# Moving the last channel tile of the 31-tap depthwise convolution from the Vector engine to GpSimd, with a scratch row in `dslots`

A Trainium2 kernel in raw Bass, reviewed for correctness before it was run.

## The reference

~~~python
import jax, jax.numpy as jnp
from jax import lax
import numpy as np
D_MODEL = 1024
BATCH = 1
SEQ = 512
DEPTH = 1
D_MIX = D_MODEL
GDN_HEADS = 4
GDN_DK = 128
GDN_DV = 128
GDN_QK = GDN_HEADS * GDN_DK
GDN_V = GDN_HEADS * GDN_DV
GDN_CONV = 4
GDN_CHUNK = 64
CF_CH = D_MIX - GDN_V
CF_KERNEL = 31
N_EXPERTS = 32
TOP_K = 4
D_FF = D_MODEL
SWIGLU_LIMIT = 7.0
SWIGLU_ALPHA = 1.702
MOE_BLOCK = 128
NORM_EPS = 1e-6
OFF_Q = 0
OFF_K = OFF_Q + GDN_QK
OFF_V = OFF_K + GDN_QK
OFF_Z = OFF_V + GDN_V
OFF_B = OFF_Z + GDN_V
OFF_A = OFF_B + GDN_HEADS
OFF_CF = OFF_A + GDN_HEADS
IN_COLS = OFF_CF + 2 * CF_CH
kernel_name = "hybrid_gdn_conformer_moe_block"
def _rmsnorm(x, w):
    xf = x.astype(jnp.float32)
    y = xf * lax.rsqrt(jnp.mean(xf * xf, axis=-1, keepdims=True) + NORM_EPS)
    return (y * w.astype(jnp.float32)).astype(x.dtype)
def _layernorm(x, w, b):
    xf = x.astype(jnp.float32)
    mu = jnp.mean(xf, axis=-1, keepdims=True)
    xc = xf - mu
    y = xc * lax.rsqrt(jnp.mean(xc * xc, axis=-1, keepdims=True) + NORM_EPS)
    return (y * w.astype(jnp.float32) + b.astype(jnp.float32)).astype(x.dtype)
def _gated_rmsnorm(o, w, z):
    of = o.astype(jnp.float32)
    y = of * lax.rsqrt(jnp.mean(of * of, axis=-1, keepdims=True) + NORM_EPS) * w.astype(jnp.float32)
    return (y * jax.nn.silu(z.astype(jnp.float32))).astype(z.dtype)
def _l2norm(t):
    return t * lax.rsqrt(jnp.sum(t * t, axis=-1, keepdims=True) + NORM_EPS)
def _causal_dwconv(x, w):
    width, ch = w.shape
    return lax.conv_general_dilated(
        x, w[:, None, :].astype(x.dtype), window_strides=(1,), padding=[(width - 1, 0)],
        dimension_numbers=("NWC", "WIO", "NWC"), feature_group_count=ch)
def _chunked_gated_delta_rule(q, k, v, g, beta):
    f32 = jnp.float32
    b, s, h, dk = q.shape
    dv = v.shape[-1]
    c = GDN_CHUNK
    n = s // c
    q = q.astype(f32) * (dk ** -0.5)
    k, v, g, beta = k.astype(f32), v.astype(f32), g.astype(f32), beta.astype(f32)
    def chunks(t):
        return t.reshape(b, n, c, h, -1).transpose(0, 3, 1, 2, 4)
    q, k, v = chunks(q), chunks(k), chunks(v)
    g = g.reshape(b, n, c, h).transpose(0, 3, 1, 2)
    beta = beta.reshape(b, n, c, h).transpose(0, 3, 1, 2)
    g = jnp.cumsum(g, axis=-1)
    causal = jnp.tril(jnp.ones((c, c), dtype=bool))
    strict = jnp.tril(jnp.ones((c, c), dtype=bool), k=-1)
    diff = g[..., :, None] - g[..., None, :]
    decay = jnp.exp(jnp.where(causal, diff, -jnp.inf))
    kb = k * beta[..., None]
    vb = v * beta[..., None]
    a_strict = jnp.where(strict, jnp.einsum("bhncd,bhnmd->bhncm", kb, k) * decay, 0.0)
    lower = jnp.eye(c, dtype=f32) + a_strict
    rhs = jnp.concatenate([vb, kb * jnp.exp(g)[..., None]], axis=-1)
    sol = lax.linalg.triangular_solve(lower, rhs, left_side=True, lower=True, unit_diagonal=True)
    u_val = sol[..., :dv]
    w_key = sol[..., dv:]
    intra = jnp.einsum("bhncd,bhnmd->bhncm", q, k) * decay
    q_dec = q * jnp.exp(g)[..., None]
    k_tail = k * jnp.exp(g[..., -1:] - g)[..., None]
    g_tot = jnp.exp(g[..., -1])
    xs = tuple(jnp.moveaxis(t, 2, 0) for t in (u_val, w_key, q_dec, k_tail, intra, g_tot))
    def step(state, inp):
        u_c, w_c, qd_c, kt_c, in_c, gt_c = inp
        v_new = u_c - jnp.einsum("bhcd,bhde->bhce", w_c, state)
        o_c = jnp.einsum("bhcd,bhde->bhce", qd_c, state) + jnp.einsum("bhcm,bhme->bhce", in_c, v_new)
        state = state * gt_c[..., None, None] + jnp.einsum("bhcd,bhce->bhde", kt_c, v_new)
        return state, o_c
    state0 = jnp.zeros((b, h, dk, dv), f32)
    _, o = lax.scan(step, state0, xs)
    return o.transpose(1, 0, 3, 2, 4).reshape(b, s, h, dv)
def _moe(xn, w_router, b_router, w_gate_up, b_gate_up, w_down, b_down):
    b, s, d = xn.shape
    t = b * s
    xt = xn.reshape(t, d)
    logits = (xt @ w_router + b_router).astype(jnp.float32)
    top_val, top_idx = lax.top_k(logits, TOP_K)
    gates = jax.nn.softmax(top_val, axis=-1)
    p = t * TOP_K
    e_flat = top_idx.reshape(p).astype(jnp.int32)
    tok_flat = jnp.arange(p, dtype=jnp.int32) // TOP_K
    g_flat = gates.reshape(p)
    order = jnp.argsort(e_flat)
    e_s, tok_s, g_s = e_flat[order], tok_flat[order], g_flat[order]
    counts = jnp.bincount(e_s, length=N_EXPERTS).astype(jnp.int32)
    padded = ((counts + MOE_BLOCK - 1) // MOE_BLOCK) * MOE_BLOCK
    start = jnp.cumsum(counts) - counts
    pend = jnp.cumsum(padded)
    pstart = pend - padded
    dest = pstart[e_s] + (jnp.arange(p, dtype=jnp.int32) - start[e_s])
    n_blocks = -(-p // MOE_BLOCK) + N_EXPERTS
    rows = n_blocks * MOE_BLOCK
    row_tok = jnp.full((rows,), t, jnp.int32).at[dest].set(tok_s)
    row_gate = jnp.zeros((rows,), jnp.float32).at[dest].set(g_s)
    blk_start = jnp.arange(n_blocks, dtype=jnp.int32) * MOE_BLOCK
    blk_exp = jnp.minimum(jnp.searchsorted(pend, blk_start, side="right"), N_EXPERTS - 1)
    x_pad = jnp.concatenate([xt, jnp.zeros((1, d), xt.dtype)], axis=0)
    xb = x_pad[row_tok].reshape(n_blocks, MOE_BLOCK, d)
    def expert_block(args):
        x_blk, e = args
        hid = x_blk @ w_gate_up[e] + b_gate_up[e]
        gate, up = hid[:, :D_FF], hid[:, D_FF:]
        gate = jnp.minimum(gate, SWIGLU_LIMIT)
        up = jnp.clip(up, -SWIGLU_LIMIT, SWIGLU_LIMIT)
        glu = gate * jax.nn.sigmoid(SWIGLU_ALPHA * gate)
        return ((up + 1.0) * glu) @ w_down[e] + b_down[e]
    yb = lax.map(expert_block, (xb, blk_exp))
    weighted = yb.reshape(rows, d).astype(jnp.float32) * row_gate[:, None]
    y = jax.ops.segment_sum(weighted, row_tok, num_segments=t + 1)[:t]
    return y.astype(xn.dtype).reshape(b, s, d)
def setup_inputs(seed: int = 0) -> dict:
    key = jax.random.key(seed)
    ks = jax.random.split(key, 20)
    f32 = jnp.float32
    nrm = lambda k, shape, sc: jax.random.normal(k, shape, f32) * sc
    return {
        "x": jax.random.normal(ks[0], (BATCH, SEQ, D_MODEL), f32),
        "attn_norm_w": 1.0 + nrm(ks[1], (DEPTH, D_MODEL), 0.02),
        "w_in": nrm(ks[2], (DEPTH, D_MODEL, IN_COLS), D_MODEL ** -0.5),
        "gdn_conv_w": nrm(ks[3], (DEPTH, GDN_CONV, 2 * GDN_QK + GDN_V), GDN_CONV ** -0.5),
        "gdn_a_log": jnp.log(jax.random.uniform(ks[4], (DEPTH, GDN_HEADS), f32, 1.0, 16.0)),
        "gdn_dt_bias": nrm(ks[5], (DEPTH, GDN_HEADS), 0.1),
        "gdn_norm_w": 1.0 + nrm(ks[6], (DEPTH, GDN_DV), 0.02),
        "cf_dw_w": nrm(ks[7], (DEPTH, CF_KERNEL, CF_CH), CF_KERNEL ** -0.5),
        "cf_dw_b": nrm(ks[8], (DEPTH, CF_CH), 0.02),
        "cf_ln_w": 1.0 + nrm(ks[9], (DEPTH, CF_CH), 0.02),
        "cf_ln_b": nrm(ks[10], (DEPTH, CF_CH), 0.02),
        "w_out": nrm(ks[11], (DEPTH, D_MIX, D_MODEL), D_MIX ** -0.5),
        "ffn_norm_w": 1.0 + nrm(ks[12], (DEPTH, D_MODEL), 0.02),
        "w_router": nrm(ks[13], (DEPTH, D_MODEL, N_EXPERTS), D_MODEL ** -0.5),
        "b_router": nrm(ks[14], (DEPTH, N_EXPERTS), 0.01),
        "w_gate_up": nrm(ks[15], (DEPTH, N_EXPERTS, D_MODEL, 2 * D_FF), D_MODEL ** -0.5),
        "b_gate_up": nrm(ks[16], (DEPTH, N_EXPERTS, 2 * D_FF), 0.02),
        "w_down": nrm(ks[17], (DEPTH, N_EXPERTS, D_FF, D_MODEL), D_FF ** -0.5),
        "b_down": nrm(ks[18], (DEPTH, N_EXPERTS, D_MODEL), 0.02),
        "final_norm_w": 1.0 + nrm(ks[19], (D_MODEL,), 0.02),
    }
def reference(x, attn_norm_w, w_in, gdn_conv_w, gdn_a_log, gdn_dt_bias, gdn_norm_w,
              cf_dw_w, cf_dw_b, cf_ln_w, cf_ln_b, w_out, ffn_norm_w, w_router, b_router,
              w_gate_up, b_gate_up, w_down, b_down, final_norm_w):
    b, s, _ = x.shape
    for l in range(DEPTH):
        h = _rmsnorm(x, attn_norm_w[l])
        proj = h @ w_in[l]
        qkv = jax.nn.silu(_causal_dwconv(proj[..., OFF_Q:OFF_Z], gdn_conv_w[l]))
        q = _l2norm(qkv[..., :GDN_QK].astype(jnp.float32).reshape(b, s, GDN_HEADS, GDN_DK))
        k = _l2norm(qkv[..., GDN_QK:2 * GDN_QK].astype(jnp.float32).reshape(b, s, GDN_HEADS, GDN_DK))
        v = qkv[..., 2 * GDN_QK:].reshape(b, s, GDN_HEADS, GDN_DV)
        z = proj[..., OFF_Z:OFF_B].reshape(b, s, GDN_HEADS, GDN_DV)
        beta = jax.nn.sigmoid(proj[..., OFF_B:OFF_A].astype(jnp.float32))
        g = -jnp.exp(gdn_a_log[l].astype(jnp.float32)) * jax.nn.softplus(
            proj[..., OFF_A:OFF_CF].astype(jnp.float32) + gdn_dt_bias[l].astype(jnp.float32))
        o = _chunked_gated_delta_rule(q, k, v, g, beta)
        out_a = _gated_rmsnorm(o, gdn_norm_w[l], z).reshape(b, s, GDN_V)
        cf = proj[..., OFF_CF:]
        u = cf[..., :CF_CH] * jax.nn.sigmoid(cf[..., CF_CH:])
        u = _causal_dwconv(u, cf_dw_w[l]) + cf_dw_b[l]
        u = jax.nn.silu(_layernorm(u, cf_ln_w[l], cf_ln_b[l]))
        mix = jnp.concatenate([out_a.astype(x.dtype), u.astype(x.dtype)], axis=-1)
        x = x + mix @ w_out[l]
        x = x + _moe(_rmsnorm(x, ffn_norm_w[l]), w_router[l], b_router[l],
                     w_gate_up[l], b_gate_up[l], w_down[l], b_down[l])
    return _rmsnorm(x, final_norm_w)
_drawn_inputs = setup_inputs
def setup_inputs(seed=0):
    import zlib
    import numpy as np
    out = dict(_drawn_inputs(seed))
    spreads = {}
    factors = {'gdn_dt_bias': 4.383, 'b_gate_up': 5.714, 'b_down': 6.606, 'final_norm_w': 2.831}
    for name, (base, spread) in spreads.items():
        noise = np.random.default_rng([zlib.crc32(name.encode()), seed]).standard_normal(out[name].shape)
        drawn = base * np.exp(spread * noise) if base else spread * noise
        out[name] = __import__('jax').numpy.asarray(drawn.astype(out[name].dtype))
    for name, factor in factors.items():
        out[name] = (out[name] * factor).astype(out[name].dtype)
    return out
~~~

## The kernel before

This version passed the check below.

Parts that the change does not touch are left out, as marked.

~~~python
from contextlib import ExitStack
import concourse.bass as bass
from concourse import mybir
F32 = mybir.dt.float32
I32 = mybir.dt.int32
BF16 = mybir.dt.bfloat16
ALU = mybir.AluOpType
ACT = mybir.ActivationFunctionType
AX_X = mybir.AxisListType.X
P = 128
CHUNK = 64
TOP_K = 4
EPS = 1e-6
LIMIT = 7.0
ALPHA = 1.702
GROUP = 32
GROUPS = 4
CAP = GROUP * GROUPS
STAGES = 4
def block_kernel(nc, x, attn_norm_w, w_in, gdn_conv_w, gdn_a_log, gdn_dt_bias, gdn_norm_w, cf_dw_w, cf_dw_b,
                 cf_ln_w, cf_ln_b, w_out, ffn_norm_w, w_router, b_router, w_gate_up, b_gate_up, w_down,
                 b_down, final_norm_w, out):
    _, SEQ, D = x.shape
    H = gdn_a_log.shape[1]
    DK = gdn_norm_w.shape[1]
    QK = H * DK
    CF = cf_dw_w.shape[2]
    TAPS = cf_dw_w.shape[1]
    CONV = gdn_conv_w.shape[1]
    E = w_router.shape[2]
    T = SEQ // P
    KC = D // P
    CT = CF // P
    TH = T * H
    HALF = D // 2
    QD = D // 4
    PAD = TAPS - 1
    OFF_Z = 3 * QK
    OFF_BA = OFF_Z + QK
    OFF_CF = OFF_BA + 2 * H
    SLOT = 2 * D
    NR_ROWS = SEQ + P
    ROUNDS_MAX = -(-SEQ // CAP)
# ... lines 44 to 48 left out
    with ExitStack() as ctx:
        def sb(name, cols, dt=F32):
            return ctx.enter_context(nc.sbuf_tensor(name, [P, cols], dt))
        def sem(name):
            return ctx.enter_context(nc.semaphore(name))
        ring = sb("ring", 8 * SLOT)
        dslots = sb("dslots", 4 * SLOT)
        rows = sb("rows", T * D)
        hbuf = sb("hbuf", T * D)
# ... lines 58 to 72 left out
        left = sb("left", ROUNDS_MAX * E + 2, I32)
        spare = sb("spare", 4 * H)
        count16 = sb("count16", 2 * P, BF16)
        tri16, ones16 = count16[:, 0:P], count16[:, P:2 * P]
        def view(t, start, *dims):
            n = 1
            for d in dims:
                n *= d
            v = t[:, start:start + n]
            names = "abcd"[:len(dims)]
            if len(dims) > 1:
                v = v.rearrange(f"p ({' '.join(names)}) -> p {' '.join(names)}",
                                **{names[i]: dims[i] for i in range(1, len(dims))})
            return v
        xr = view(rows, 0, T, D)
        ktail = view(rows, 0, H, T, P)
        uval = view(rows, H * SEQ, H, T, P)
        hT = view(hbuf, 0, KC, SEQ)
        x2 = view(hbuf, 0, T, D)
        wqT = view(wq, 0, H, 2 * T, P)
        bgu_rows = wq[0:E, 0:2 * D]
        ubuf = view(dslots, 0, CT, SEQ + PAD)
        o0 = CT * (SEQ + PAD)
        cacc = view(dslots, o0, CT, SEQ)
        o0 += CT * SEQ
        Am, X, XT, Pm, DT, Dm = (view(dslots, o0 + i * SEQ, T, P) for i in range(6))
        o0 += 6 * SEQ
        assert o0 <= 4 * SLOT
        xn = view(convbuf, 0, 2, D)
        zero_rows = intra[:, 0:D]
        thbuf = convbuf[:, 2 * (SEQ + CONV - 1):]
        o0 = 2 * D
        onehot = rows[:, o0:o0 + T * GROUPS * P // 2].bitcast(BF16)
        o0 += T * GROUPS * P // 2
        tg = rows[:, o0:o0 + T * E * 3].bitcast(BF16)
        qT = [qkbuf[:, 2 * SEQ * i:2 * SEQ * i + SEQ] for i in range(2)]
        kT = [qkbuf[:, 2 * SEQ * i + SEQ:2 * SEQ * (i + 1)] for i in range(2)]
        xnT = [view(qkbuf, D * i, KC, P) for i in range(2)]
        vT = vbuf[:, :]
        intraT = view(intra, 0, H, T, P)
        zr = view(zrows, 0, T, QK)
        kbgv = view(kbg, 0, T, P)
        preb = [convbuf[:, i * (SEQ + CONV - 1):(i + 1) * (SEQ + CONV - 1)] for i in range(2)]
        th = [thbuf[:, i * SEQ:(i + 1) * SEQ] for i in range(2)]
        sq = [sqbuf[:, i * SEQ:(i + 1) * SEQ] for i in range(2)]
        (ident, ones, triu, blk, half0, half1, strict, trif) = (consts[:, i * P:(i + 1) * P] for i in range(8))
        LEVELS = [1, 2, 4, 8, 16, 32]
        lmask = {s: consts[:, (8 + i) * P:(9 + i) * P] for i, s in enumerate(LEVELS)}
        lmask1t = consts[:, 16 * P:17 * P]
        epst = consts[:, 14 * P:14 * P + 1]
        zero1 = consts[:, 14 * P + 1:14 * P + 2]
        one1 = consts[:, 14 * P + 2:14 * P + 3]
        iota_e = consts[:, 14 * P + 32:14 * P + 64]
        thr = consts[:, 14 * P + 64:14 * P + 64 + ROUNDS_MAX - 1]
        slotbase = consts[:, 15 * P:15 * P + GROUPS]
# ... lines 128 to 130 left out
        def take(*dims):
# ... lines 132 to 135 left out
            off[0] += n
            return v
        PT = take(CT, 52)
        bgu = take(2 * KC, E)
# ... lines 140 to 158 left out
        S = view(sqbuf, 0, H, P)
        vn = view(sqbuf, SEQ, H, P)
        osb = [view(dslots, CT * (SEQ + PAD) + CT * SEQ + i * SEQ, H, P) for i in range(2)]
        osq = view(dslots, CT * (SEQ + PAD) + CT * SEQ + 2 * SEQ, H, P)
        mixT = [view(dslots, CT * (SEQ + PAD) + CT * SEQ + (3 + i) * SEQ, H, P) for i in range(2)]
        normrow = view(dslots, CT * (SEQ + PAD) + CT * SEQ + 5 * SEQ, P)
        router = take(KC, E)
        assert off[0] <= 2048, off[0]
        lgT = vbuf[:, 0:P]
        GT = vbuf[0:E, :]
# ... lines 169 to 181 left out
        bank = [ctx.enter_context(nc.psum_tensor(f"bank{i}", [P, 512], F32)) for i in range(8)]
        xn_dram = nc.dram_tensor("xn_rows", [NR_ROWS, D], F32, kind="Internal").ap()
        acc_dram = nc.dram_tensor("acc_rows", [NR_ROWS, D], F32, kind="Internal").ap()
# ... lines 185 to 195 left out
        consts_ready, masks_ready, zeros_ready = sem("consts_ready"), sem("masks_ready"), sem("zeros_ready")
        params_turned, params_ready, bias_turned, bias_ready = (sem(n) for n in (
            "params_turned", "params_ready", "bias_turned", "bias_ready"))
        rstdx_ready, xs_ready, x_turned, h_act, h_dve = (sem(n) for n in (
            "rstdx_ready", "xs_ready", "x_turned", "h_act", "h_dve"))
        ab_done, ab_copied, ab_turned, g_ready, gsum_done, gc_ready = (sem(n) for n in (
            "ab_done", "ab_copied", "ab_turned", "g_ready", "gsum_done", "gc_ready"))
        ab_dve, ab_act, ga_ready = sem("ab_dve"), sem("ab_act"), sem("ga_ready")
        proj_done, proj_act, proj_dve = (sem(n) for n in ("proj_done", "proj_act", "proj_dve"))
        conv_ready, tanh_ready, silu_ready, sq_ready = (sem(n) for n in (
            "conv_ready", "tanh_ready", "silu_ready", "sq_ready"))
# ... lines 207 to 212 left out
        uw_done, uw_ready = sem("uw_done"), sem("uw_ready")
        cacc_ready, mean_done, xc_ready, csq_ready, var_done, crs_ready, cy_ready, cth_ready, cmix_ready = (
            sem(n) for n in ("cacc_ready", "mean_done", "xc_ready", "csq_ready", "var_done", "crs_ready",
                             "cy_ready", "cth_ready", "cmix_ready"))
        ws_done, vn_ready, su_done, s_ready, o_done, o_copied = (sem(n) for n in (
# ... lines 218 to 235 left out
            def __init__(self, eng, s):
                self.eng, self.s, self.n = eng, s, 0
            def mark(self, ins):
                ins.then_inc(self.s, 1)
                self.n += 1
            def settle(self):
                self.eng.wait_ge(self.s, self.n)
        TILES = [("cf", i // 2, i % 2) for i in range(2 * CT)]
        TILES += [("qkv", i // 3, i % 3) for i in range(3 * H)]
        TILES += [("z", t, 0) for t in range(T)]
        NT = len(TILES)
        Q0 = 2 * CT
        Z0 = Q0 + 3 * H
        CF_A, CF_B = OFF_CF, OFF_CF + CF
        UNITS = [CF_A, CF_B, CF_A + 256, CF_B + 256, 0, QK, 2 * QK, 256, QK + 256, 2 * QK + 256]
        UNIT_OF = {}
        for i in range(2 * CT):
            UNIT_OF[i] = (2 * (i // 4) + i % 2, (i // 2) % 2)
        for i in range(3 * H):
            UNIT_OF[Q0 + i] = (4 + 3 * (i // 6) + i % 3, (i // 3) % 2)
        NU = len(UNITS) + 2
        LAST_TILE = {}
        for i, (u, _) in UNIT_OF.items():
            LAST_TILE[u] = max(LAST_TILE.get(u, 0), i)
        LAST_TILE[NU - 2] = LAST_TILE[NU - 1] = NT - 1
        GDN_STEPS = 16
        XX_STEPS = 2 * len(LEVELS) - 1
        PER_SLOT = [5, 5, 6]
        def gdn_of(s):
            if s < Q0 + 4 or s >= Q0 + 4 + 3 * H:
                return None, []
            h, k = divmod(s - Q0 - 4, 3)
            a = sum(PER_SLOT[:k])
            return h, list(range(a, a + PER_SLOT[k]))
        def unit_ap(u):
            return view(ring, (u % 8) * SLOT, KC, 256) if u < NU - 2 else view(ring, (u % 8) * SLOT, 4, 512)
        def tokens_left(engine, i):
            return engine.value_load(left[0:1, bass.ds(i, 1)], min_val=0, max_val=SEQ)
        def visits_less_two(engine):
            return engine.value_load(n_iter[0:1, 0:1], min_val=E - 2, max_val=E * ROUNDS_MAX - 2)
        def bank_of(s):
            return bank[s % 3]
        PAIRS = [(bank[0], bank[1]), (bank[2], bank[7])]
        block = ctx.enter_context(nc.Block())
        @block.sync
        def _(sp):
            sp.dma_start(xr[:, 0, :], x2d[0:P, :]).then_inc(x_in[0], 16)
            for i, v in enumerate((cf_dw_b, cf_ln_w, cf_ln_b)):
                sp.dma_start(prow[TAPS + i:TAPS + i + 1, :], v).then_inc(param_in, 16)
            sp.dma_start(prow[34:46, :], gdn_conv_w[0].rearrange("w (s c) -> (w s) c", s=3)).then_inc(param_in, 16)
            sp.dma_start(prow[46:48, :], attn_norm_w.rearrange("o (r c) -> (o r) c", r=2)).then_inc(param_in, 16)
            sp.dma_start(prow[48:50, :], ffn_norm_w.rearrange("o (r c) -> (o r) c", r=2)).then_inc(param_in, 16)
            for t in range(1, T):
                sp.dma_start(xr[:, t, :], x2d[t * P:(t + 1) * P, :]).then_inc(x_in[t], 16)
            for u in range(NU):
                if u >= 8:
                    sp.wait_ge(proj_done, LAST_TILE[u - 8] + 1)
                if u < NU - 2:
                    src = win[:, :, UNITS[u]:UNITS[u] + 256]
                else:
                    c = 4 * (u - NU + 2)
                    src = win[:, c:c + 4, OFF_Z:OFF_Z + QK]
# ... lines 298 to 306 left out
            def down(i, u):
                e = i % E
                sp.dma_start(view(dslots, u * SLOT, 2, D),
                             w_down[0, e, 2 * u * P:(2 * u + 2) * P, :].rearrange("(c p) n -> p c n", p=P)
                             ).then_inc(slot_in[8 + u], 16)
# ... lines 312 to 348 left out
            sp.wait_ge(last_out, 16 * T)
        @block.gpsimd
        def _(pool):
            own = Own(pool, pool_self)
            def sel(v, pattern, base, ch, op=ALU.is_ge):
                own.mark(nc.gpsimd.affine_select(out=v, in_=v, compare_op=op, fill=0.0, base=base,
                                                 pattern=pattern, channel_multiplier=ch))
                own.settle()
            own.mark(nc.gpsimd.memset(consts[:, 0:14 * P], 1.0))
            own.mark(nc.gpsimd.memset(lmask1t, 1.0))
            for b in preb:
                own.mark(nc.gpsimd.memset(b[:, 0:CONV - 1], 0.0))
            own.mark(nc.gpsimd.memset(epst, EPS))
            own.mark(nc.gpsimd.memset(zero1, 0.0))
            own.mark(nc.gpsimd.memset(one1, 1.0))
            own.settle()
            nc.gpsimd.affine_select(out=ident, in_=ident, compare_op=ALU.is_equal, fill=0.0, base=0,
                                    pattern=[[-1, P]], channel_multiplier=1).then_inc(consts_ready, 1)
            nc.gpsimd.memset(zero_rows, 0.0).then_inc(zeros_ready, 1)
            pool.wait_ge(zeros_ready, 1)
            pool.dma_start(xn_dram[SEQ:NR_ROWS, :], zero_rows).then_inc(zero_out, 16)
# ... lines 370 to 389 left out
            sel(v, [[0, P // 2], [-1, 2]], 0, 0)
            own.mark(nc.gpsimd.iota(iota_e, pattern=[[1, E]], base=0, channel_multiplier=0,
                                    allow_small_or_imprecise_dtypes=True))
            own.mark(nc.gpsimd.iota(thr, pattern=[[CAP, ROUNDS_MAX - 1]], base=CAP, channel_multiplier=0,
                                    allow_small_or_imprecise_dtypes=True))
            own.mark(nc.gpsimd.iota(tokp, pattern=[[0, 1]], base=0, channel_multiplier=1,
                                    allow_small_or_imprecise_dtypes=True))
            own.mark(nc.gpsimd.iota(view(slot_no, 0, GROUPS, 4, GROUP),
                                    pattern=[[GROUP, GROUPS], [0, 4], [1, GROUP]], base=0, channel_multiplier=0,
                                    allow_small_or_imprecise_dtypes=True))
            for j in range(4):
                a = GROUP * j
                own.settle()
                own.mark(nc.gpsimd.iota(slotbase[a:a + GROUP, :], pattern=[[GROUP, GROUPS]], base=SEQ,
                                        channel_multiplier=1, allow_small_or_imprecise_dtypes=True))
                own.mark(nc.gpsimd.memset(jcol[a:a + GROUP, :], float(j)))
            own.settle()
            nc.gpsimd.memset(ubuf[:, :, 0:PAD], 0.0).then_inc(masks_ready, 1)
            def square(h, part):
                n = 2 * h + part
                pool.wait_ge(silu_ready, 3 * h + part + 1)
                if n >= 2:
                    pool.wait_ge(norm_ready, n - 1)
                src = (qT, kT)[part][h % 2]
                nc.gpsimd.tensor_tensor(sq[n % 2], src, src, ALU.mult).then_inc(sq_ready, 1)
            def mask_decays(h):
                bc = lambda m: m.rearrange("p (o c) -> p o c", o=1).to_broadcast([P, T, P])
                pool.wait_ge(dec_ready, 2 * h + 1)
                nc.gpsimd.tensor_tensor(Dm, Dm, bc(strict), ALU.mult).then_inc(dmask_ready, 1)
                pool.wait_ge(dec_ready, 2 * h + 2)
                nc.gpsimd.tensor_tensor(DT, DT, bc(triu), ALU.mult).then_inc(dmask_ready, 1)
            pool.wait_ge(ga_ready, 1)
            for s in range(Q0, NT + 1):
                h, steps = gdn_of(s)
                if 0 in steps:
                    mask_decays(h)
                i = s - 1 - Q0
                if 0 <= i < 3 * H and i % 3 < 2:
                    square(*divmod(i, 3))
            pool.wait_ge(xc_ready, CT)
            for j in range(CT):
                nc.gpsimd.tensor_tensor(ubuf[:, j, 0:SEQ], cacc[:, j, :], cacc[:, j, :], ALU.mult).then_inc(
                    csq_ready, 1)
            for t in range(T):
                pool.wait_ge(o_copied, 2 * t + 2)
                if t >= 1:
                    pool.wait_ge(oss_ready, t)
                nc.gpsimd.tensor_tensor(osq, osb[t % 2], osb[t % 2], ALU.mult).then_inc(osq_ready, 1)
            for t in range(T):
                pool.wait_ge(xn_ready, t + 1)
                pool.dma_start(xn_dram[t * P:(t + 1) * P, :], xn[:, t % 2, :]).then_inc(xn_out[t % 2], 16)
            for i in range(2):
                pool.wait_ge(xn_out[i], 16 * T // 2)
            pool.wait_ge(zero_out, 32)
            def fetch_rows(now, stage, copies):
                nc.gpsimd.tensor_copy(now[:, :], idx[:, bass.ds(stage * GROUPS, GROUPS)]).then_inc(rows_known, 1)
                pool.wait_ge(rows_known, copies)
                pool.sem_inc(pool_step, 1)
            def gather(g):
                pool.indirect_dma_start(out=xg[:, g, :], out_offset=None, in_=xn_q,
                                        in_offset=bass.IndirectOffsetOnAxis(ap=idx_in[:, g:g + 1], axis=0),
                                        bounds_check=None).then_inc(gathered, 16)
            def scatter(g):
                pool.indirect_dma_start(out=acc_q,
                                        out_offset=bass.IndirectOffsetOnAxis(ap=idx_out[:, g:g + 1], axis=0),
                                        in_=yb[:, g, :], in_offset=None,
                                        compute_op=ALU.add).then_inc(scattered, 16)
            def idle(k, done):
# ... lines 458 to 483 left out
            m = visits_less_two(pool)
            pool.sem_inc(landed, 1)
            pool.wait_ge(idx_ready, 3)
            pool.wait_ge(xt_done, 2)
# ... lines 488 to 490 left out
            with pool.Fori(1, m + 2) as i:
                pool.wait_ge(idx_ready, i + 3)
                pool.wait_ge(xt_done, i + 2)
                pool.sem_inc(pool_step, 1)
                fetch_rows(idx_in, (i + 2) % STAGES, i * 2 + 2)
                for g in range(2):
                    gather(g)
                full_or_idle(i + 2, gather, lambda g: idle(g - 2, gathered))
                pool.wait_ge(y_ready, i + 1)
                pool.sem_inc(pool_step, 1)
                fetch_rows(idx_out, (i - 1) % STAGES, i * 2 + 3)
                for g in range(2):
                    scatter(g)
                full_or_idle(i - 1, scatter, lambda g: idle(g, scattered))
                pool.wait_ge(scattered, i * (16 * GROUPS))
                pool.sem_inc(landed, 1)
            pool.wait_ge(y_ready, m + 3)
            pool.sem_inc(pool_step, 1)
            fetch_rows(idx_out, (E - 1) % STAGES, m * 2 + 6)
            for g in range(GROUPS):
# ... lines 511 to 514 left out
        def _(act):
            own = Own(act, act_self)
            A = nc.scalar.activation
            act.preload_act_table_set("natural_log_exp_and_others")
            act.dma_start(prow[0:TAPS, :], cf_dw_w[0]).then_inc(param_in, 16)
            act.dma_start(wab, win[:, :, OFF_BA:OFF_BA + 2 * H]).then_inc(gate_in, 16)
            act.dma_start(dtb, gdn_dt_bias[0:1, :].to_broadcast([P, H])).then_inc(gate_in, 16)
# ... lines 522 to 534 left out
            act.dma_start(ffnw[:, :], ffn_norm_w[0:1, :].to_broadcast([P, D])).then_inc(wr_in, 16)
            act.wait_ge(params_ready, 1)
            for c in range(0, KC, 2):
                act.wait_ge(x_turned, c + 1)
# ... lines 539 to 556 left out
            def tile_copy(s):
                kind, a, b = TILES[s]
                if kind == "cf":
                    if b == 1:
                        act.wait_ge(proj_done, s + 1)
                        if a >= 2:
                            act.wait_ge(proj_dve, a - 1)
                        if a == 0:
                            act.wait_ge(ab_turned, 1)
# ... lines 566 to 572 left out
                else:
                    act.wait_ge(proj_done, s + 1)
                    act.wait_ge(silu_ready, 3 * H)
                    if a >= 1:
                        act.wait_ge(proj_dve, CT + a)
                    A(th[1], bank_of(s)[:, :], ACT.Tanh, scale=0.5).then_inc(proj_act, 1)
            def tile_tanh(s):
# ... lines 580 to 587 left out
                if i == 0:
                    act.wait_ge(proj_dve, CT)
                A(th[1], dst, ACT.Tanh, scale=0.5).then_inc(tanh_ready, 1)
            def tile_rs(s):
# ... lines 592 to 682 left out
            for n in range(2 * T):
# ... lines 684 to 687 left out
                if n == 3:
# ... lines 689 to 692 left out
                    for j in range(CT):
                        act.wait_ge(act_self, own.n - CT + j + 1)
                        A(ubuf[:, j, 0:SEQ], cacc[:, j, :], ACT.Tanh).then_inc(cth_ready, 1)
                    act.preload_act_table_set("natural_log_exp_and_others")
                if n == 4:
# ... lines 698 to 736 left out
            def sigmoid_gate(visit):
                act.wait_ge(g2_ready, visit)
                A(sg, g2, ACT.Sigmoid, scale=ALPHA).then_inc(sg_ready, 1)
            act.sem_inc(y_ready, 1)
            act.wait_ge(gu_used, KC)
            hid_copy()
# ... lines 743 to 768 left out
        def _(dve):
            own = Own(dve, dve_self)
            V = nc.vector
            bcm = lambda m: m.rearrange("p (o c) -> p o c", o=1).to_broadcast([P, T, P])
            dve.wait_ge(params_turned, 1)
            own.mark(V.tensor_copy(PT[:, :, 0:50], view(bank[3], 0, CT, 64)[:, :, 0:50]))
            own.settle()
            own.mark(V.tensor_scalar(PT[:, :, 0:TAPS], PT[:, :, 0:TAPS], 0.5, None, ALU.mult))
            own.mark(V.tensor_scalar(PT[:, :, 32:34], PT[:, :, 32:34], 0.5, None, ALU.mult))
            own.settle()
            dve.sem_inc(params_ready, 1)
            for t in range(T):
                dve.wait_ge(rstdx_ready, t + 1)
                V.tensor_scalar(xr[:, t, :], xr[:, t, :], rstdx[:, t:t + 1], None, ALU.mult).then_inc(xs_ready, 1)
            for c in range(1, KC, 2):
                dve.wait_ge(x_turned, c + 1)
                V.tensor_scalar(hT[:, c, :], bank[c][:, :], PT[:, c % CT, 46 + c // CT:47 + c // CT], None,
                                ALU.mult).then_inc(h_dve, 1)
            dve.wait_ge(ab_turned, 1)
# ... lines 788 to 794 left out
            own.mark(V.tensor_scalar(beta, thb, 0.5, 0.5, ALU.mult, ALU.add))
            own.mark(V.tensor_scalar(ym, ym, 0.0, None, ALU.max))
            own.settle()
            own.mark(V.tensor_scalar(betah, beta, 0.5, None, ALU.mult))
            dve.wait_ge(ab_act, 2)
            own.mark(V.tensor_tensor(ym, ym, yl, ALU.add))
            own.settle()
            V.scalar_tensor_tensor(out=gg, in0=ym, scalar=-1.0,
                                   in1=nA.rearrange("p (o h) -> p o h", o=1).to_broadcast([P, T, H]),
                                   op0=ALU.mult, op1=ALU.mult).then_inc(g_ready, 1)
            dve.wait_ge(gsum_done, 1)
            own.mark(V.tensor_copy(gc, view(bank[4], 64, T, H)))
            own.settle()
            own.mark(V.tensor_tensor(kts, view(bank[4], 96, T, H), gc, ALU.subtract))
            own.settle()
            dve.sem_inc(gc_ready, 1)
            dve.wait_ge(ab_act, 3)
            V.tensor_tensor(ge, beta, eg, ALU.mult).then_inc(ga_ready, 1)
            def cf_value(j):
                dve.wait_ge(proj_act, j + 1)
                V.scalar_tensor_tensor(out=ubuf[:, j, PAD:], in0=th[j % 2], scalar=1.0,
                                       in1=bank_of(2 * j)[:, :], op0=ALU.add, op1=ALU.mult
                                       ).then_inc(proj_dve, 1)
            tap_at = [0]
            def taps(n, j_max):
                for _ in range(n):
                    j, k = divmod(tap_at[0], TAPS)
                    if j > j_max or j >= CT:
                        return
                    if k == 0:
                        dve.wait_ge(proj_dve, j + 1)
                        own.mark(V.tensor_scalar(cacc[:, j, :], ubuf[:, j, 0:SEQ], PT[:, j, 0:1],
                                                 PT[:, j, TAPS:TAPS + 1], ALU.mult, ALU.add))
                    else:
                        own.settle()
                        own.mark(V.scalar_tensor_tensor(out=cacc[:, j, :], in0=ubuf[:, j, k:k + SEQ],
                                                        scalar=PT[:, j, k:k + 1], in1=cacc[:, j, :],
                                                        op0=ALU.mult, op1=ALU.add))
                    tap_at[0] += 1
                    if k == TAPS - 1:
                        own.settle()
                        dve.sem_inc(cacc_ready, 1)
            def conv4(s):
                kind, h, b = TILES[s]
                if kind != "qkv":
                    return
                i = 3 * h + b
                dst = (qT[h % 2], kT[h % 2], vT)[b]
                dve.wait_ge(proj_act, CT + i + 1)
                if b < 2 and h >= 2:
                    dve.wait_ge(qk_done, h - 1)
                    dve.wait_ge(kv_turned, h - 1)
                if b == 2 and h >= 1:
                    dve.wait_ge(kv_turned, h)
                w = lambda k: PT[:, h, 34 + 3 * k + b:35 + 3 * k + b]
                own.mark(V.tensor_scalar(dst, preb[i % 2][:, 0:SEQ], w(0), None, ALU.mult))
                for k in range(1, CONV):
                    own.settle()
# ... lines 853 to 857 left out
            def silu(s):
                kind, h, b = TILES[s]
                if kind == "z":
                    dve.wait_ge(proj_act, CT + 3 * H + h + 1)
                    V.scalar_tensor_tensor(out=zr[:, h, :], in0=th[1], scalar=1.0, in1=bank_of(s)[:, :],
                                           op0=ALU.add, op1=ALU.mult).then_inc(proj_dve, 1)
                if kind != "qkv":
                    return
                i = 3 * h + b
                dst = (qT[h % 2], kT[h % 2], vT)[b]
# ... lines 868 to 870 left out
            def norm(s):
                kind, h, b = TILES[s]
                if kind != "qkv" or b == 2:
                    return
                dst = (qT[h % 2], kT[h % 2])[b]
                dve.wait_ge(rs_ready, 2 * h + b + 1)
                V.scalar_tensor_tensor(out=dst, in0=dst, scalar=0.5 * (DK ** -0.5 if b == 0 else 1.0),
                                       in1=sq[b], op0=ALU.mult, op1=ALU.mult).then_inc(norm_ready, 1)
            def level(h, s):
# ... lines 880 to 888 left out
            def gdn(h, k):
                if k == 0:
# ... lines 891 to 897 left out
                    dve.wait_ge(diff_ready, 2 * h + 1)
                    V.tensor_scalar(DT, DT, 0.0, None, ALU.min).then_inc(diff_ready, 1)
                if k == 1:
                    dve.wait_ge(egb_ready, h + 1)
# ... lines 902 to 908 left out
                    own.settle()
                    dve.sem_inc(qd_ready, 1)
                if k == 2:
                    dve.wait_ge(dmask_ready, 2 * h + 1)
# ... lines 913 to 931 left out
                if k == 3:
# ... lines 933 to 937 left out
                    own.settle()
                    dve.sem_inc(kv_ready, 1)
                if 5 <= k < 15:
                    s = LEVELS[1 + (k - 5) // 2]
                    if k % 2 == 1:
                        level(h, s)
                    else:
                        level_x(h, s)
            dve.wait_ge(masks_ready, 1)
            own.mark(V.tensor_copy(tri16, trif))
            own.mark(V.tensor_copy(ones16, ones))
            for s in range(NT + 1):
                h, steps = gdn_of(s)
                p = s - 1
                if 1 <= s <= 2 * CT and s % 2 == 0:
                    cf_value(s // 2 - 1)
                jobs = []
                tap = lambda n: (lambda: taps(n, CT - 1 if s >= Q0 else (s - 2) // 2))
                if p >= 0:
                    jobs += [tap(2) if p >= Z0 else lambda: conv4(p), lambda: None, lambda: silu(p)]
                if s >= 2:
                    if 0 in steps:
                        steps = [0, 1, 2, 3]
                        jobs = [jobs[0], lambda: None, lambda: None, jobs[2], lambda: norm(s - 2), tap(1)]
                    elif steps:
                        jobs[1] = tap(1)
                        jobs += [tap(1), tap(1), lambda: norm(s - 2), tap(3)]
                    else:
                        jobs += [tap(4), lambda: norm(s - 2), tap(3)]
                for n in range(max(len(steps), len(jobs))):
                    if n < len(steps):
                        gdn(h, steps[n])
                    if n < len(jobs):
                        jobs[n]()
            while tap_at[0] < CT * TAPS:
                taps(1, CT)
            def conf_center():
                dve.wait_ge(mean_done, 1)
                for j in range(CT):
                    V.scalar_tensor_tensor(out=cacc[:, j, :], in0=bank[1][:, :], scalar=-1.0 / CF,
                                           in1=cacc[:, j, :], op0=ALU.mult, op1=ALU.add).then_inc(xc_ready, 1)
            def router_scale():
                dve.wait_ge(wr_in, 48)
                for r in range(2):
                    ins = V.tensor_tensor(router[:, CT * r:CT * (r + 1), :], router[:, CT * r:CT * (r + 1), :],
                                          PT[:, :, 48 + r:49 + r].to_broadcast([P, CT, E]), ALU.mult)
                ins.then_inc(router_ready, 1)
            def conf_scale():
                dve.wait_ge(crs_ready, 1)
                for j in range(CT):
                    dve.wait_ge(csq_ready, j + 1)
                    V.tensor_tensor(cacc[:, j, :], cacc[:, j, :], vbuf[:, :], ALU.mult).then_inc(cy_ready, 1)
            def conf_silu():
                for j in range(CT):
                    dve.wait_ge(cth_ready, j + 1)
                    V.scalar_tensor_tensor(out=cacc[:, j, :], in0=ubuf[:, j, 0:SEQ], scalar=1.0,
                                           in1=cacc[:, j, :], op0=ALU.add, op1=ALU.mult).then_inc(cmix_ready, 1)
            def z_weight():
                dve.wait_ge(late_in, 16)
                dve.wait_ge(proj_dve, CT + T)
                for t in range(T):
                    zt = zr[:, t, :].rearrange("p (h c) -> p h c", h=H)
# ... lines 1000 to 1003 left out
            def rec(n):
                t, f = divmod(n, 2)
                b = CHUNK * f
                if n == 0:
                    dve.wait_ge(su_done, 1)
                    V.tensor_copy(S, view(bank[5], 0, H, P)).then_inc(s_ready, H)
                    return
                dve.wait_ge(ws_done, n)
                V.tensor_tensor(vn[b:b + CHUNK, :, :], uval[b:b + CHUNK, :, t, :],
# ... lines 1013 to 1030 left out
            def residual(t):
# ... lines 1032 to 1036 left out
                own.settle()
                dve.sem_inc(x2_ready, 1)
            def normed(t):
                dve.wait_ge(rstd2_ready, t + 1)
# ... lines 1041 to 1047 left out
            def route(t):
# ... lines 1049 to 1057 left out
                own.mark(V.max_index(i8.bitcast(mybir.dt.uint32), m8, lg))
                own.mark(V.tensor_scalar(e4, m8[:, 0:TOP_K], m8[:, 0:1], None, ALU.subtract))
                own.settle()
                dve.sem_inc(mx_ready, 1)
                own.mark(V.tensor_copy(pr4, i8.bitcast(mybir.dt.uint32)[:, 0:TOP_K]))
                dve.wait_ge(ex_ready, t + 1)
                own.mark(V.reciprocal(sums[:, 1:2], sums[:, 0:1]))
                own.settle()
                own.mark(V.tensor_scalar(e4, e4, sums[:, 1:2], None, ALU.mult))
                own.settle()
                own.mark(V.tensor_scalar(Gm[:, t, :], iota_e, pr4[:, 0:1], e4[:, 0:1], ALU.is_equal, ALU.mult))
                for k in range(1, TOP_K):
# ... lines 1070 to 1073 left out
                    own.settle()
                V.tensor_scalar(Msk[:, t, :], Gm[:, t, :], 0.0, None, ALU.is_gt).then_inc(gate_ready, 1)
            rec(0)
            conf_center()
# ... lines 1078 to 1139 left out
            STEPS_IDX = 7
# ... lines 1141 to 1203 left out
            def act_part(e, visit, base):
# ... lines 1205 to 1217 left out
                dve.sem_inc(half_read, 1)
                V.tensor_scalar(g2, g2, LIMIT, None, ALU.min).then_inc(g2_ready, 1)
                dve.wait_ge(ht_done, visit * 2)
                for g in range(GROUPS):
# ... lines 1222 to 1235 left out
            STEPS_ACT = 2 * GROUPS + 2
            LOOP_OWN = STEPS_IDX + STEPS_ACT
# ... lines 1238 to 1255 left out
        def _(pe):
            M = nc.tensor.matmul
            TR = nc.tensor.transpose
# ... lines 1259 to 1263 left out
            for t in range(T):
                pe.wait_ge(xs_ready, t + 1)
                if t == 0:
                    pe.wait_ge(params_ready, 1)
                for c in range(KC):
                    ins = TR(bank[c][:, t * P:(t + 1) * P], xr[:, t, c * P:(c + 1) * P], ident)
# ... lines 1270 to 1298 left out
            def free_bank(s):
# ... lines 1300 to 1303 left out
                if kind == "cf":
                    pe.wait_ge(proj_dve, a + 1)
                elif kind == "qkv":
                    pe.wait_ge(proj_act, CT + 3 * a + b + 1)
                else:
                    pe.wait_ge(proj_dve, CT + a + 1)
            def proj(s, c):
                kind, a, b = TILES[s]
# ... lines 1312 to 1337 left out
            def gdn(h, k):
# ... lines 1339 to 1373 left out
                if 5 <= k < 15:
                    lv = 1 + (k - 5) // 2
                    if k % 2 == 1:
                        pe.wait_ge(xx_ready, XX_STEPS * h + (2 if lv == 1 else 2 * lv - 1))
                        for t in range(T):
                            ins = M(bank[5][:, t * P:(t + 1) * P], Am[:, t, :], XT[:, t, :], start=True, stop=True)
# ... lines 1380 to 1396 left out
            AT = {0: (1, 3, 5, 7, 8), 5: (2, 4, 5, 7, 8), 10: (1, 2, 4, 5, 7, 8)}
# ... lines 1398 to 1414 left out
            def conf_mean():
                pe.wait_ge(cacc_ready, CT)
                pe.wait_ge(proj_dve, CT + T)
                for j in range(CT):
                    ins = M(bank[1][:, :], ones, cacc[:, j, :], start=(j == 0), stop=(j == CT - 1))
# ... lines 1420 to 1692 left out
_INS = ['x', 'attn_norm_w', 'w_in', 'gdn_conv_w', 'gdn_a_log', 'gdn_dt_bias', 'gdn_norm_w', 'cf_dw_w', 'cf_dw_b',
        'cf_ln_w', 'cf_ln_b', 'w_out', 'ffn_norm_w', 'w_router', 'b_router', 'w_gate_up', 'b_gate_up', 'w_down',
        'b_down', 'final_norm_w']
def kernel(**inputs):
# ... lines 1697 to 1702 left out
    for name in _INS:
        a = _np.ascontiguousarray(inputs[name])
        arrays[f"in_{name}_dram"] = a
        args.append(nc.dram_tensor(f"in_{name}_dram", a.shape, _mybir.dt.from_np(a.dtype), kind="ExternalInput").ap())
    shape = tuple(inputs['x'].shape)
    args.append(nc.dram_tensor("out_0_dram", shape, _mybir.dt.float32, kind="ExternalOutput").ap())
# ... lines 1709 to 1712 left out
~~~

## The change

The conformer branch's depthwise convolution runs 31 taps on each of four channel tiles, all on the Vector engine. The change gives the last tile (`POOL_TILES = 1`) to GpSimd, which interleaves its taps with the squares and decay masks it already computes. GpSimd forms each product after the first in a new scratch view `tap`, adds it into `cacc`, and raises `cacc_ready` once when the tile is finished. The Vector engine keeps the other three tiles and has more room for the delta-rule steps.

~~~diff
--- before.py
+++ after.py
@@ -96,8 +96,10 @@
         cacc = view(dslots, o0, CT, SEQ)
         o0 += CT * SEQ
         Am, X, XT, Pm, DT, Dm = (view(dslots, o0 + i * SEQ, T, P) for i in range(6))
         o0 += 6 * SEQ
+        tap = view(dslots, o0, SEQ)
+        o0 += SEQ
         assert o0 <= 4 * SLOT
         xn = view(convbuf, 0, 2, D)
         zero_rows = intra[:, 0:D]
         thbuf = convbuf[:, 2 * (SEQ + CONV - 1):]
@@ -259,8 +261,9 @@
             LAST_TILE[u] = max(LAST_TILE.get(u, 0), i)
         LAST_TILE[NU - 2] = LAST_TILE[NU - 1] = NT - 1
         GDN_STEPS = 16
         XX_STEPS = 2 * len(LEVELS) - 1
+        POOL_TILES = 1
         PER_SLOT = [5, 5, 6]
         def gdn_of(s):
             if s < Q0 + 4 or s >= Q0 + 4 + 3 * H:
                 return None, []
@@ -417,16 +420,41 @@
                 pool.wait_ge(dec_ready, 2 * h + 1)
                 nc.gpsimd.tensor_tensor(Dm, Dm, bc(strict), ALU.mult).then_inc(dmask_ready, 1)
                 pool.wait_ge(dec_ready, 2 * h + 2)
                 nc.gpsimd.tensor_tensor(DT, DT, bc(triu), ALU.mult).then_inc(dmask_ready, 1)
+            tap_at = [0]
+            def taps(n):
+                for _ in range(n):
+                    j, k = divmod(tap_at[0], TAPS)
+                    j += CT - POOL_TILES
+                    if j >= CT:
+                        return
+                    if k == 0:
+                        pool.wait_ge(proj_dve, j + 1)
+                        own.mark(nc.gpsimd.tensor_scalar(cacc[:, j, :], ubuf[:, j, 0:SEQ], PT[:, j, 0:1],
+                                                         PT[:, j, TAPS:TAPS + 1], ALU.mult, ALU.add))
+                    else:
+                        own.mark(nc.gpsimd.tensor_scalar(tap, ubuf[:, j, k:k + SEQ], PT[:, j, k:k + 1],
+                                                         None, ALU.mult))
+                        own.settle()
+                        own.mark(nc.gpsimd.tensor_tensor(cacc[:, j, :], cacc[:, j, :], tap, ALU.add))
+                    tap_at[0] += 1
+                    if k == TAPS - 1:
+                        own.settle()
+                        pool.sem_inc(cacc_ready, 1)
             pool.wait_ge(ga_ready, 1)
+            pool.wait_ge(params_ready, 1)
             for s in range(Q0, NT + 1):
                 h, steps = gdn_of(s)
                 if 0 in steps:
                     mask_decays(h)
                 i = s - 1 - Q0
                 if 0 <= i < 3 * H and i % 3 < 2:
                     square(*divmod(i, 3))
+                    taps(2)
+                else:
+                    taps(3)
+            taps(POOL_TILES * TAPS)
             pool.wait_ge(xc_ready, CT)
             for j in range(CT):
                 nc.gpsimd.tensor_tensor(ubuf[:, j, 0:SEQ], cacc[:, j, :], cacc[:, j, :], ALU.mult).then_inc(
                     csq_ready, 1)
@@ -818,9 +846,9 @@
             tap_at = [0]
             def taps(n, j_max):
                 for _ in range(n):
                     j, k = divmod(tap_at[0], TAPS)
-                    if j > j_max or j >= CT:
+                    if j > j_max or j >= CT - POOL_TILES:
                         return
                     if k == 0:
                         dve.wait_ge(proj_dve, j + 1)
                         own.mark(V.tensor_scalar(cacc[:, j, :], ubuf[:, j, 0:SEQ], PT[:, j, 0:1],
@@ -968,9 +996,9 @@
                     if n < len(steps):
                         gdn(h, steps[n])
                     if n < len(jobs):
                         jobs[n]()
-            while tap_at[0] < CT * TAPS:
+            while tap_at[0] < (CT - POOL_TILES) * TAPS:
                 taps(1, CT)
             def conf_center():
                 dve.wait_ge(mean_done, 1)
                 for j in range(CT):
~~~

## The check

The check is the build for the chip, then a run in the instruction-level simulator with its race detector on. The run must end, and the outputs must be finite and agree with the reference within bounds. The ways it can end:

A. it passes
B. a data race: two accesses to the same memory (SBUF, PSUM or DRAM) that nothing orders, a PSUM bank conflict among them
C. a semaphore race: a wait that different increments can meet, or an increment or clear that is not ordered with a wait and can change what the wait sees
D. deadlock or hang: instructions wait on each other for ever, whether the build finds the cycle, the simulator stops, or the run times out
E. NaN or inf turns up in an output or on the way
F. wrong values: finite, but they differ from the reference by more than the check allows
G. a read of memory that was never written or still holds another tile's data, or an access out of bounds
H. the build refuses the kernel: no space, an operand or instruction that the hardware rules do not allow, or a check of the builder such as low-precision accumulation
I. the chip stops the program with an error

## The review, before the run

Sizes used: SEQ=512, TAPS=31, CT=4, H=4, T=4, Q0=8, NT=24, SLOT=2048.

**Space for `tap`.** `ubuf` ends at 2168, `cacc` at 4216 and the six matrices at 7288, so `tap` covers 7288..7800 of 8192 and the assert holds. The later views on the same base (`osb`, `osq`, `mixT`, `normrow`) stay below 7288. The later `down` load into slot 3 (6144..8191) overwrites `tap`. That slot also holds `mixT[1]` and `normrow`, so its release must already follow late mix work. That work comes after `conf_mean`, which waits for the GpSimd tile. The SP lines with the actual wait are not shown.

**Inputs of the GpSimd taps.**
- `pool.wait_ge(proj_dve, j + 1)` with j=3 waits for 4. The first four increments all come from `cf_value`, so `ubuf[:, 3, PAD:]` is written.
- The zero pad is GpSimd's own memset, with no settle after it. The Vector engine waits on `masks_ready` before any `cf_value`, so `proj_dve` carries that order back.
- `PT` is covered by the new `pool.wait_ge(params_ready, 1)`.

**Read-after-write inside the GpSimd loop.** From k=1 on, `own.settle()` stands between the product and the add. It waits for every earlier mark, including the previous add into `cacc`, so both add operands are settled.

**Write-after-read on `tap`.** This place deserves the least trust. The add of tap k reads `tap`, and the product of tap k+1 rewrites it with no settle between. Both instructions run on GpSimd in program order, over the same partitions. The Trainium skill's "GPSIMD Engine Reference" warns of a Pool instruction reading partitions another core wrote. Here each core touches only its own partitions and finishes its share of one instruction before the next. Only a detector that demands a semaphore for same-engine write-after-read would object.

**`cacc_ready` counts.** The Vector engine now gives 3 (`j >= CT - POOL_TILES` returns) and GpSimd gives 1. `conf_mean` waits for CT=4, the full total, so no subset of increments can meet it. Both engines settle before `sem_inc`.

**Trip counts.** The GpSimd loop runs s=8..24. s=8 gives 3 taps, and each following group of three slots gives 2+2+3=7. 3+4·7=31 is reached at s=20. Later calls compute j=4 and return, and the trailing `taps(POOL_TILES * TAPS)` does nothing. The Vector `while` bound becomes 93, matching its early return, so it ends.

**Deadlock.** GpSimd first blocks at s=8 on `cf_value(3)`. That needs only earlier projection tiles and ACT tanh, neither of which waits on GpSimd squares. After that, taps wait only on `pool_self`.

**Order formerly implied by the Vector taps.** Three Vector tiles now finish near s=17 instead of s=23, so `cacc_ready` no longer implies a late Vector position. `conf_mean` also has `pe.wait_ge(proj_dve, CT + T)`, which covers the last z read of bank 1. Settles inside the Vector taps disappear from the later slots. The visible silu and norm steps are ordered through round trips with other engines. The level steps wait on TensorE products. Part of that code is hidden.

**After the convolution.** `conf_center` rewrites `cacc[:, 3]` after `mean_done`, hence after GpSimd's increment. GpSimd's squares overwrite `ubuf[:, 3, 0:SEQ]` after `xc_ready`, and its own tap reads have settled by then.

**Names and rules.** The Vector block's `tap` lambda is local to that function, so GpSimd sees the outer view. All operands are fp32 in SBUF with no PSUM. The pointer scalars share one dtype.

**Numerics.** A separate multiply and add in fp32 in the same tap order changes rounding at most. Every byte of `tap` and `cacc` is written before it is read.

Chances: A 0.82, B 0.08, C 0.02, D 0.02, E 0.01, F 0.02, G 0.01, H 0.02, I 0.00.

Forecast: A

## The result

The version failed with a data race.

~~~text
RaceCondition: Single-core race (core 0)
WRITE(dslots) without proper synchronization with prior op READ(dslots) which is Pool instruction #62, but this WRITE is only synchronized with Pool instructions through #61.
Prior Instruction I-383 :  PL TensorTensor wait:S[pool_self]>=51 out=[dt.float32@dslots_set+3704:[[8192, 128], [1, 512]]] in=[dt.float32@dslots_set+3704:[[8192, 128], [1, 512]], dt.float32@dslots_set+7288:[[8192, 128], [1, 512]]] op=AluOpType.add  update:S[pool_self]++1
Current Instruction I-384 :  PL TensorScalarPtr out=[dt.float32@dslots_set+7288:[[8192, 128], [1, 512]]] in=[dt.float32@dslots_set+1628:[[8192, 128], [1, 512]], dt.float32@small_set+158:[[2048, 128], [1, 1]]] op0=AluOpType.mult reverse0=False op1=AluOpType.bypass reverse1=False apply_transpose=False is_tensor_scalar_addr=False is_scalar_tensor_tensor=False is_tensor_tensor_scan=False negate_second_output=False  update:S[pool_self]++1
~~~

## The repair

A later version passed the same check. Against the failing version:

~~~diff
--- before.py
+++ after.py
@@ -427,18 +427,19 @@
                     j, k = divmod(tap_at[0], TAPS)
                     j += CT - POOL_TILES
                     if j >= CT:
                         return
                     if k == 0:
                         pool.wait_ge(proj_dve, j + 1)
                         own.mark(nc.gpsimd.tensor_scalar(cacc[:, j, :], ubuf[:, j, 0:SEQ], PT[:, j, 0:1],
                                                          PT[:, j, TAPS:TAPS + 1], ALU.mult, ALU.add))
                     else:
+                        own.settle()
                         own.mark(nc.gpsimd.tensor_scalar(tap, ubuf[:, j, k:k + SEQ], PT[:, j, k:k + 1],
                                                          None, ALU.mult))
                         own.settle()
                         own.mark(nc.gpsimd.tensor_tensor(cacc[:, j, :], cacc[:, j, :], tap, ALU.add))
                     tap_at[0] += 1
                     if k == TAPS - 1:
                         own.settle()
                         pool.sem_inc(cacc_ready, 1)
             pool.wait_ge(ga_ready, 1)
~~~

## Why

**The fault.** The scratch view `tap` is one row buffer that every tap reuses. In the failing version the GpSimd loop issues this for each k from 1 on:

- a product, `nc.gpsimd.tensor_scalar(tap, ubuf[:, j, k:k + SEQ], ...)`, which writes `tap`;
- `own.settle()`;
- an add, `nc.gpsimd.tensor_tensor(cacc[:, j, :], cacc[:, j, :], tap, ALU.add)`, which reads `tap`.

The settle orders the product before its own add. No `own.settle()` stands between that add and the product of the next tap, which overwrites `tap`. That is a write after a read on one engine, and in the reported pair there is no semaphore wait between the two.

**Which trip it is.** The offsets fix it.

- `tap` starts at 4·542 + 4·512 + 6·512 = 7288, the offset that I-383 reads and I-384 writes.
- `cacc[:, 3, :]` starts at 2168 + 1536 = 3704, the output of I-383.
- `ubuf[:, 3, k:]` starts at 3·542 + k = 1626 + k, and I-384 reads 1628, so k = 2.
- The scalar at 158 agrees: 3·52 + 2 for `PT[:, 3, 2:3]`.

So I-383 is the add of k=1 and I-384 the product of k=2. Both fall in the first call. At s = Q0 the value of `i` is -1, so the `else` branch runs `taps(3)`, which covers k = 0, 1 and 2. This is the earliest point at which `tap` is rewritten.

**The semaphore arithmetic.** I-383 carries `wait:S[pool_self]>=51`. This is the settle after the k=1 product, so mark 51 is that product and mark 52 is the add. I-384 carries no wait. The latest wait on `pool_self` before it reaches 51, which covers the product and not the add. This fits the tool's wording: the write is synchronized through #61, and the prior reader is #62. The same pair, with no settle between its two instructions, recurs for every k from 2 to 30. The run stopped at the first.

**The repair.** The diff is a single line: an `own.settle()` at the top of the `else` branch. For k ≥ 2 the product now waits until `pool_self` reaches the count that includes the previous add. The reader of `tap` has then completed before `tap` is rewritten. This is a real ordering, so it cures the hazard as the detector defines it. It also holds across calls: `mask_decays` and `square` use other semaphores, but `own.n` still counts the last add.

At k=1 the new settle only waits for the k=0 instruction, which starts `cacc`. That wait is not needed for `tap`, which has no earlier reader there. The older settle between product and add is still needed, because it orders the write of `tap` before its read. The repaired version passed, so no other part of the change, including the split of `cacc_ready` and the new tap bounds, needed altering to pass.

**Alternatives.** Alternating two scratch rows would also work on paper, since the settle before add k+1 already covers add k. It does not fit in `dslots` as laid out: 7800 + 512 = 8312 exceeds 8192 (not run).

**Not settled.** The runs do not show whether the unrepaired order gives wrong numbers, nor what the added waits cost in time.

## On a chip

Probably only the checker objects, though no chip run is shown. The Trainium skill's "GPSIMD Engine Reference" says each Q7 core starts its share of the next instruction after finishing its share of the last, and warns about partitions written by a different core. Both instructions here cover all 128 partitions from the same start, so each core would rewrite only rows of `tap` it has itself finished reading; this is an inference from that page, not a measurement.

## The review in hindsight

The review found the exact pair: "The add of tap k reads `tap`, and the product of tap k+1 rewrites it with no settle between." It also marked this as the place deserving the least trust. It then closed the doubt with an argument about Q7 cores, and added: "Only a detector that demands a semaphore for same-engine write-after-read would object." The check is such a detector, and B was left at 0.08.

What was assumed without checking is that program order on one engine counts as ordering for the race detector. The printed code pointed the other way. GpSimd has an `Own` counter on `pool_self`, whose `settle` makes the engine wait on its own marked instructions. `sel` settles after each in-place select, and the Vector taps settle before each accumulate. Those are mostly reads of fresh results, but they show that program order was not relied on for the dependent instructions there. The count was also available: the last wait before the k=2 product covers the marks up to the k=1 product and not the k=1 add. An argument about chip behaviour was used to answer a question about the checker.

The remaining points on space, `cacc_ready` counts, trip counts and deadlock did not stand in the way of the repaired version passing.

## What to carry to other kernels

When one instruction is split into a product into scratch and an accumulate out of it, check both directions on the scratch: the write before its read, and the read before the next write. With a single scratch buffer, a settle between the two halves covers the first and not the second. Under this race detector, same-engine program order did not order a GpSimd write after a GpSimd read, so find the last self-wait before the rewrite and see whether its count includes the reader. Keep the question of harm on the chip apart from the question of whether the check accepts the order.
